# A change to a kernel

A Trainium2 kernel in raw Bass. Each change is traced through the code before it is run; then its result is given, and at the end why.

## The inputs

From the reference program:

~~~python
D_MODEL = 1024
BATCH = 1
SEQ = 512
DEPTH = 1
MLSTM_HEADS = 4
MLSTM_HEAD_DIM = D_MODEL // MLSTM_HEADS
MLSTM_WIDTH = MLSTM_HEADS * MLSTM_HEAD_DIM
MLSTM_CONV = 4
MLSTM_CHUNK = 128
ATTN_GROUPS = ((128, 1), (512, 4), (2048, 16))
ATTN_HEADS_PER_GROUP = 8
ATTN_HEAD_DIM = 64
ATTN_N_GROUPS = len(ATTN_GROUPS)
ATTN_HEADS = ATTN_N_GROUPS * ATTN_HEADS_PER_GROUP
ATTN_WIDTH = ATTN_HEADS * ATTN_HEAD_DIM
ATTN_OUT = ATTN_HEADS_PER_GROUP * ATTN_HEAD_DIM
ATTN_BLOCK = 128
N_BUCKETS = 32
MAX_DISTANCE = 2048
D_FF = -(-8 * D_MODEL // (3 * 256)) * 256
EPS = 1e-6
IN_SIZES = (MLSTM_WIDTH, MLSTM_WIDTH, MLSTM_WIDTH, 2 * MLSTM_HEADS, MLSTM_WIDTH,
            ATTN_WIDTH, ATTN_WIDTH, ATTN_WIDTH, 2 * D_MODEL)
IN_WIDTH = sum(IN_SIZES)
GLA_HEADS = 4
GLA_DK = 128
GLA_DV = 256
GLA_GATE_RANK = 16
GLA_TAU = 16.0
GLA_CHUNK = 64
NSA_HEADS = 8
NSA_GROUPS = 2
NSA_REP = NSA_HEADS // NSA_GROUPS
NSA_DH = 64
NSA_CMP_LEN = 32
NSA_CMP_STRIDE = 16
NSA_SLC_LEN = 64
def setup_inputs(seed=0):
    out = dict(first_inputs(seed))
    for name, value in second_inputs(seed + 1).items():
        if name != "x":
            out[name + "_2"] = value
    return out
def setup_inputs(seed=0):
    import zlib
    import numpy as np
    out = dict(_drawn_inputs(seed))
    spreads = {}
    factors = {'conv_b': 5.586, 'mlstm_norm_g': 4.632, 'nsa_cmp_pe_k_2': 29.98, 'norm_ffn_g': 3.435}
    for name, (base, spread) in spreads.items():
        noise = np.random.default_rng([zlib.crc32(name.encode()), seed]).standard_normal(out[name].shape)
        drawn = base * np.exp(spread * noise) if base else spread * noise
        out[name] = jnp.asarray(drawn.astype(out[name].dtype))
    for name, factor in factors.items():
        out[name] = (out[name] * factor).astype(out[name].dtype)
    return out
~~~

## The kernel

This version passes the check below. Parts that the changes do not touch are left out, as marked.

~~~python
import numpy as np
import concourse.bass as bass
from concourse import mybir
from contextlib import ExitStack
D = 1024
S = 512
DFF = 2816
NR = 3
NW = 3
FFN_PARTS = [(0, 8), (8, 16), (16, 22)]
EPS = 1e-6
NEG = -1e30
COLS = {}
_at = 0
for _name, _n in [("mix_g", 8), ("conv_w", 64), ("conv_b", 16), ("mnorm", 8), ("ffn_g", 8), ("final_g", 8),
                  ("pre2", 8), ("post2", 8), ("fpre2", 8), ("fpost2", 8), ("balpha", 4), ("glag", 2),
                  ("bif", 2), ("eps", 1), ("one", 1), ("nhalf", 8), ("pek", 16), ("pev", 16)]:
    COLS[_name] = _at
    _at += _n
# ... lines 20 to 26 stand in the diff
    _at += _n
NCON = _at
# ... lines 29 to 36 left out
    def add(name, j, k0=0, k=8):
# ... lines 38 to 88 left out
    return u
BUSY_DVE = ("qm", "km", "vm", "om", "qa", "ka", "va", "gb", "nq", "kc", "vc", "ks", "vs",
# ... lines 91 to 97 stand in the diff
SB = [2, 3, 4]
# ... lines 99 to 105 stand in the diff
    def __init__(self, sem, reached, by=1):
        self.sem, self.reached, self.by, self.n = sem, reached, by, 0
    def next(self, *name):
        self.n += self.by
        self.named(*name)
        return self.sem, self.by
# ... lines 112 to 116 left out
    def wait_ge(self, sem, value):
        if sem is not None and self.passed.get(id(sem), 0) < value:
            self.passed[id(sem)] = value
            self.eng.wait_ge(sem, value)
# ... lines 121 to 123 left out
class Order:
    def __init__(self):
        self.ring, self.taken, self.turn = [0, 1, 2, 3], 0, 0
        self.holder, self.bank, self.before, self.later = {}, {}, {}, []
        self.turns_apart, self.fresh = False, None
    def hold(self, bank, *key):
        self.bank[key], self.before[key] = bank, self.holder.get(bank)
        self.holder[bank] = key
    def sum_bank(self, *key):
        self.hold(self.ring[self.taken % len(self.ring)], *key)
        self.taken += 1
    def turn_bank(self, *key):
        self.hold(6 + self.turn % 2, *key)
        self.turn += 1
    def none(self, *a):
# ... lines 139 to 145 stand in the diff
    split_yg = compress_load = compress_blocks = compress = compress_out = none
    enter_nsa = nsa_scores = nsa_softmax = nsa_scale = nsa_turn = nsa_out = none
    few_scores = few_softmax = few_scale = few_turn = few_out = keep_yn = split_yn = none
    post_factor = post_norm = post_next = post_add = finish = none
class Fill:
# ... lines 151 to 169 left out
    def quarters(self, n):
        for _ in range(n):
            self.step()
            self.done += 1
# ... lines 174 to 187 left out
def flush(e, turns=True):
    settle(e)
    for _ in range(len(e.later)):
        what, i, part = e.later.pop(0)
        if what == "unit":
            name = UNITS[i][0]
            if name in TOKENS and part == 1:
                if not turns:
                    e.later.append((what, i, part))
                    continue
                e.turn_bank("tokens", i)
            e.after(i, part)
            if part < PARTS.get(name, 1):
                e.later.append(("unit", i, part + 1))
        elif what == "decay":
            e.decay(i, part)
            if part < 2:
                e.later.append(("decay_on", i, part + 1))
        elif what == "decay_on":
            e.later.append(("decay", i, part))
        elif what == "log_sigmoids":
            e.log_sigmoids_end(i)
            if i == 0:
                e.decay(0, 0)
                e.later.append(("decay_on", 0, 1))
            if i < 3:
                e.later.append(("log_sigmoids", i + 1, 1))
        elif what == "yg":
            e.split_yg(i)
        elif what == "final":
            e.final_norm(i)
            if i < 7:
                e.later.append(("final", i + 1, 1))
def flush_all(e):
    while e.later:
        flush(e)
def ahead(e, i):
    if i + 2 < len(UNITS):
        e.split(i + 2)
    settle(e)
    if i + 5 < len(UNITS):
        e.load(i + 5)
# ... lines 230 to 236 left out
def evict(e, i):
    e.evict(i)
    if UNITS[i][0] == "gr":
        e.fresh = i
    if UNITS[i][0] in PARTS or UNITS[i][:1] + UNITS[i][2:3] == ("down", 16):
        e.later.append(("unit", i, 1))
def unit(e, i):
    nk = UNITS[i][3]
    ahead(e, i)
    e.sum_bank("sum", i)
    if nk == 6:
        e.products(i, range(6))
    else:
        e.products(i, range(nk // 2))
        flush(e, not e.turns_apart)
        e.products(i, range(nk // 2, nk))
    flush(e, not e.turns_apart)
    evict(e, i)
# ... lines 255 to 322 left out
def lead_first(e):
# ... lines 324 to 339 left out
    ahead(e, 3)
    e.ones()
# ... lines 342 to 348 stand in the diff
    evict(e, 1)
    e.sum_bank("sum", 4)
# ... lines 351 to 354 left out
    ahead(e, 5)
    e.gates_2()
# ... lines 357 to 378 stand in the diff
        n = (6, 8, 8, 11)[h]
        fill = Fill(e, range(at, at + n), 1)
        at += n
# ... lines 382 to 388 stand in the diff
        fill.quarters(6)
        e.normed(h)
# ... lines 391 to 393 left out
            mlstm_scores(e, 4)
        fill.drain(h == 3)
# ... lines 396 to 403 stand in the diff
    if h < 4:
        for x in range(3):
# ... lines 406 to 419 left out
def attention_blocks(e):
    items = [(hp, b) for hp in range(4) for b in range(4)]
    at, e.turns_apart = unit_of("qa", 1), True
    for m, (hp, b) in enumerate(items):
        if b == 0:
            n = 9 if hp < 3 else 8
            fill = Fill(e, range(at, at + n), 4 if hp < 3 else 7)
# ... lines 427 to 488 left out
    at = unit_of("gate" + sfx)
# ... lines 490 to 499 left out
    at = unit_of("small2")
# ... lines 501 to 569 left out
    at = unit_of("mg")
    items = [(i, *x) for i in range(4) for x in [(), *NSA_PARTS]]
    fill = Fill(e, range(at, at + 24), len(items) + 1.5)
# ... lines 573 to 593 left out
    for m, it in enumerate(items):
# ... lines 595 to 632 left out
def program(e):
# ... lines 634 to 639 left out
    post(e, "post2")
# ... lines 641 to 647 stand in the diff
    ALU = mybir.AluOpType
    ACT = mybir.ActivationFunctionType
    AX = mybir.AxisListType.X
    with ExitStack() as ctx:
# ... lines 652 to 654 left out
        HH = sb("HH", [128, 8, 512], r32)
        HL = sb("HL", [128, 8, 512], r32)
        AH = sb("AH", [128, 8, 512], r32)
        AL = sb("AL", [128, 8, 512], r32)
        RAW = sb("RAW", [128, NR, 1024])
        WH = sb("WH", [128, NW, 1024], r32)
        WL = sb("WL", [128, NW, 1024], r32)
        C = sb("C", [128, NCON])
        COL = sb("COL", [128, NCOL])
        AR = sb("AR", [128, 20224])
        PS = ctx.enter_context(nc.psum_tensor("PS", [128, 8, 512], f32))
        RB = sb("RB", [128, 512])[:, :]
        VT = sb("VT", [128, 512])
# ... lines 668 to 671 left out
        def signal(name, by=1):
            s = Signal(ctx.enter_context(nc.semaphore(name)), reached, by)
            signals.append(s)
            return s
        def at(*name):
            return reached[name] if counted else reached.get(name, (None, 0))
# ... lines 678 to 684 left out
        pe_done = {n: signal("pe_" + n) for n in ("norm", "mlstm", "attn", "gla", "nsa")}
        act_done = {n: signal("act_" + n) for n in ("norm", "mlstm", "attn", "ffn", "gla", "nsa")}
        dve_done = {n: signal("dve_" + n) for n in ("norm", "mlstm", "attn", "ffn", "gla", "nsa")}
        pool_done = {n: signal("pool_" + n) for n in ("norm", "mlstm", "ffn", "gla")}
        raw_in = [signal(f"raw_in{i}", 16) for i in range(NR)]
# ... lines 690 to 695 stand in the diff
        V = A = T = G = S = Mute()
        def f(ap):
            return ap.bitcast(f32)
# ... lines 699 to 705 stand in the diff
            return con("ident", 0, n, 0, n)
        def part(a, n):
            assert a + n <= 20224
            return AR[:, a:a + n]
        def parts(a, *sizes):
            out = []
            for n in sizes:
# ... lines 713 to 718 stand in the diff
            dims = [list(ap.ap[0])] + ([list(outer)] if outer else []) + [[-1, n]]
            return bass.AP(ap.tensor, ap.offset + start, dims)
        def wide(x, n):
            return bass.AP(x.tensor, x.offset, [list(x.ap[0]), [1, x.shape[1]], [0, n]])
        def spread_column(x, n=128):
# ... lines 724 to 733 stand in the diff
        wo = [0, 512, 896, 1152]
# ... lines 735 to 739 left out
        strips, own, e_x, t_x, share, low, norm_x = (shr[:, a:b] for a, b in (
            (0, 64), (64, 128), (128, 144), (64, 80), (144, 160), (0, 8), (8, 16)))
# ... lines 742 to 746 left out
        BLK = [part(0, 992), part(1024, 992)]
# ... lines 748 to 752 left out
        qe, ke, kdt, gv = [qe0, qe1], [ke0, ke1], [kdt0, kdt1], [gv0, gv1]
# ... lines 754 to 760 left out
        glam = con("glam").bitcast(i32)
# ... lines 762 to 799 left out
        def gate_tile(i):
            name, j, k0, nk = UNITS[i]
# ... lines 802 to 807 stand in the diff
            return ap.rearrange("p (r u) -> p u r", r=4)
# ... lines 809 to 816 left out
            return acc if n == 0 else (a, b)[n % 2]
# ... lines 818 to 824 stand in the diff
                return (xc[:, 0:512] if hp == 0 else VT[:, :]), heads_of(SLOT[hp % 2][:, o:o + 512])
            if name == "gk":
# ... lines 827 to 830 left out
        class Sync(Order):
            def start(s):
# ... lines 833 to 843 left out
                S.dma_start(C[:, n:NCON], con_d[:, n:NCON]).then_inc(*con_rest_in.next("con_rest"))
            def load(s, i):
                name, j, k0, nk = UNITS[i]
                if i >= NR:
                    sp.wait_ge(*at("lo", i - NR))
                d = S.dma_start(RAW[:, i % NR, 0:nk * 128], wst_d[i, :, 0:nk * 128])
                d.then_inc(*raw_in[i % NR].next("raw", i))
            def store_vectors(s):
# ... lines 852 to 857 stand in the diff
            def load_bias(s, hp):
                if hp > 1:
                    sp.wait_ge(*at("free", "qk", hp - 2, 3, 0))
                for i in (0, 1):
                    for g, a, n in ((2, 0, 128), (1, 128, 128), (0, 256, 256)):
                        src = bass.AP(scr_d.tensor, scr_d.offset + (g * 32 + 2 * hp + i) * 384, [[1, 128], [1, n]])
                        d = S.dma_start(BI[hp % 2][:, 512 * i + a:512 * i + a + n], src)
                        d.then_inc(*bias_in[hp % 2].next("bias", hp, i, g))
# ... lines 866 to 884 left out
        class Tensor(Order):
            def free(s, *key):
                if s.before[key]:
                    pe.wait_ge(*at("free", *s.before[key]))
            def products(s, i, ks):
                name, j, k0, nk = UNITS[i]
                XH, XL, x = moving(name, k0)
                out = PS[:, s.bank["sum", i], :]
                for k in ks:
                    wh, wl = WH[:, i % NW, k * 128:(k + 1) * 128], WL[:, i % NW, k * 128:(k + 1) * 128]
                    if k == 0:
                        s.free("sum", i)
                        pe.wait_ge(*at("lo", i))
                    pe.wait_ge(*at(x, "lo", k))
                    T.matmul(out, wh, XH[:, k, :], start=k == 0, stop=False)
                    T.matmul(out, wh, XL[:, k, :], start=False, stop=False)
                    m = T.matmul(out, wl, XH[:, k, :], start=False, stop=k == nk - 1)
                    if k == nk - 1:
                        m.then_inc(*unit_sum.next("unit", i))
# ... lines 904 to 928 left out
            def spread(s, norm, what="spread", c=0, root=None):
# ... lines 930 to 936 left out
                t.then_inc(*pe_done["norm"].next(what, norm))
# ... lines 938 to 940 left out
            def post_factor(s, name):
# ... lines 942 to 948 stand in the diff
                if name == "small2":
                    pe.wait_ge(*at("tanh", i))
                    for n in range(4):
                        t = T.transpose(PS[:, b, 24 * n:24 * n + 24], gts[0:24, n * 128:(n + 1) * 128], ident(24))
                else:
                    src, dst = unit_tokens(i)
# ... lines 955 to 958 left out
            def bias_vector(s, g):
# ... lines 960 to 964 left out
                t.then_inc(*pe_done["mlstm"].next("vector_sum", g))
            def gate_columns(s):
# ... lines 967 to 970 left out
                for q in range(4):
# ... lines 972 to 999 stand in the diff
                for t_ in range(4):
# ... lines 1001 to 1009 stand in the diff
                pe.wait_ge(*at("normed", h, 3))
                s.free("hm", h, j)
# ... lines 1012 to 1014 left out
                t.then_inc(*pe_done["mlstm"].next("hm_turned", h, j))
# ... lines 1016 to 1140 left out
            def nsa_scores(s, it):
                i, n, branches = it
                W = 128 * (n + 1)
# ... lines 1144 to 1201 left out
        class Scalar(Order):
# ... lines 1203 to 1248 left out
            def evict(s, i):
                name, j, k0, nk = UNITS[i]
                if name in ("om", "ga", "gb", "mg", "mn"):
                    act.wait_ge(*at("free", "sum", i))
                    x = gate_tile(i)
                    A.activation(x, x, ACT.Tanh, scale=0.5).then_inc(*act_done["attn"].next("tanh", i))
                elif name == "small2":
                    act.wait_ge(*at("free", "sum", i))
                    t = A.activation(gts[0:24, :], gts[0:24, :], ACT.Tanh, scale=0.5)
                    t.then_inc(*act_done["attn"].next("tanh", i))
                elif name == "out":
                    act.wait_ge(*at("free", "sum", i))
                    s.scaled_hi("h2", AH, j, XT[:, j, :], col("ffn_g", j))
                    s.square("n2", j, XT[:, j, :])
                elif name in ("gate", "gate2"):
                    act.wait_ge(*at("free", "sum", i))
                    x = ffn_tile(name, j, 0)
                    A.activation(x, x, ACT.Silu, scale=1.0).then_inc(*act_done["ffn"].next("silu", i))
                elif name in ("up", "up2"):
                    x, X, a = ("f", HH, j // 8 * 8) if name == "up" else ("f2", AH, j // 8 * 8)
                    act.wait_ge(*at("free", "sum", i))
                    t = A.activation(X[:, j - a, :], ffn_tile(name, j, 2), ACT.Copy, scale=1.0)
                    t.then_inc(*act_done["ffn"].next(f"{x}{a}", "hi", j - a))
                elif name == "out2":
                    act.wait_ge(*at("unit", i))
                    s.square("post2", j, PS[:, s.bank["sum", i], :])
                elif name == "down2" and k0 == 16:
                    act.wait_ge(*at("free", "sum", i))
                    s.square("fpost2", j, OT2[:, j, :])
            def after(s, i, p):
# ... lines 1279 to 1285 stand in the diff
                    s.square("n3", j, XT[:, j, :])
                    s.square("n4", j, XT[:, j, :], col("final_g", j))
# ... lines 1288 to 1291 left out
            def gates_log(s):
                act.wait_ge(*at("gate_abs"))
                t = A.activation(r2, r2, ACT.Exp, scale=-1.0)
                t.then_inc(*act_done["mlstm"].next("gate_exp"))
                act.wait_ge(*at("gate_exp"))
                t = A.activation(r2, r2, ACT.Ln, bias=col("one", 0, 0, 4))
                t.then_inc(*act_done["mlstm"].next("gate_ln"))
            def gates_2(s):
# ... lines 1300 to 1328 stand in the diff
                    t = A.activation(hm[:, t_ * 256:(t_ + 1) * 256], PS[:, s.bank["numer", h, t_], 0:256], ACT.Copy,
                                     scale=stat[:, t_:t_ + 1])
                    t.then_inc(*act_done["mlstm"].next("free", "numer", h, t_))
            def split_ya(s, h):
                for j in (0, 1):
                    act.wait_ge(*at("free", "hm", h, j))
                    t = A.activation(AH[:, 2 * h + j, :], ya[j], ACT.Copy, scale=1.0)
                    t.then_inc(*act_done["mlstm"].next("ya", "hi", 2 * h + j))
# ... lines 1337 to 1441 left out
        class Vector(Order):
# ... lines 1443 to 1500 left out
            def evict(s, i):
# ... lines 1502 to 1585 left out
                elif name in ("kc", "vc", "ks", "kw"):
                    dst = {"kc": NKC, "vc": NVC, "ks": NKS, "kw": NKW}[name]
# ... lines 1588 to 1608 left out
                    t.then_inc(*dve_done["mlstm"].next("conv", i, q))
            def after(s, i, p):
# ... lines 1611 to 1623 stand in the diff
                    V.tensor_scalar(x, x, 0.5, 0.5, ALU.mult, ALU.add).then_inc(*dve_done["attn"].next("gate", i))
# ... lines 1625 to 1628 left out
                elif name in ("pb", "pn"):
                    x, XH, XL, src = ("mt", HH, HL, MG3) if name == "pb" else ("mt2", AH, AL, NM3)
                    s.rest_of(x, XH, XL, j, src[:, j, :])
                elif name == "gr":
                    x = rr[:, j % 2 * 512:j % 2 * 512 + 512]
                    dve.wait_ge(*at("tanh", i))
                    t = V.scalar_tensor_tensor(out=x, in0=th2, scalar=1.0, in1=x, op0=ALU.add, op1=ALU.mult)
                    t.then_inc(*dve_done["gla"].next("gate", i))
                elif name == "small2":
                    dve.wait_ge(*at("turned", i))
                    t = V.tensor_scalar(GT[:, :], PS[:, s.bank["tokens", i], 0:96], 0.5, 0.5, ALU.mult, ALU.add)
                    t.then_inc(*dve_done["gla"].next("free", "tokens", i))
                else:
                    s.kept(i, name, j)
# ... lines 1643 to 1650 stand in the diff
                    dve.wait_ge(*at("across", j - 2, 1))
                dve.wait_ge(*at("turned", i))
# ... lines 1653 to 1660 stand in the diff
                s.scaled(2, r0, 0, 4).then_inc(*dve_done["mlstm"].next("gate_i"))
                s.scaled(2, r1, 32, 36).then_inc(*bank_read.next("free", "sum", 2))
                dve.wait_ge(*at("gate_i"))
                V.tensor_scalar(r0, r0, col("bif", 0, 0, 4), None, ALU.add, ALU.bypass).then_inc(
                    *dve_done["mlstm"].next("gate_i2"))
                dve.wait_ge(*at("free", "sum", 2))
                V.tensor_scalar(r1, r1, col("bif", 1, 0, 4), None, ALU.add, ALU.bypass).then_inc(
# ... lines 1668 to 1672 left out
            def gates_2(s):
# ... lines 1674 to 1678 left out
                V.tensor_tensor_scan(r2, r3, r1, 0.0, ALU.mult, ALU.add).then_inc(*dve_done["mlstm"].next("gate_b"))
                dve.wait_ge(*at("gate_b"))
                V.tensor_tensor(r0, r0, r2, ALU.subtract).then_inc(*dve_done["mlstm"].next("gate_a"))
                dve.wait_ge(*at("gate_a"))
                V.tensor_tensor_scan(r1, r3, r0, 0.0, ALU.mult, ALU.max).then_inc(*dve_done["mlstm"].next("gate_M"))
                dve.wait_ge(*at("gate_M"))
                V.tensor_tensor(r2, r2, r1, ALU.add).then_inc(*dve_done["mlstm"].next("gate_m"))
            def gate_columns(s):
                b = s.bank["columns",]
# ... lines 1688 to 1698 stand in the diff
                for t_ in range(4):
                    x, a = SCORES[t_]
                    n, o = 512 - 128 * t_, wo[t_]
                    dve.wait_ge(*at("scored", h, 3 if x == 1 else t_))
                    dve.wait_ge(*at("exp", h, t_))
                    t = V.scalar_tensor_tensor(out=WT[:, o:o + n], in0=PS[:, s.bank["scores", h, x], a:a + n],
                                               scalar=1.0 / 64.0, in1=WT[:, o:o + n], op0=ALU.mult, op1=ALU.mult)
# ... lines 1706 to 1711 stand in the diff
                dve.wait_ge(*at("summed", h, 3))
# ... lines 1713 to 1716 left out
                V.tensor_tensor(d, d, den, ALU.max).then_inc(*dve_done["mlstm"].next("divisor_2", h))
# ... lines 1718 to 1727 left out
            def normed(s, h):
# ... lines 1729 to 1733 left out
            def gated(s, h, j):
                dve.wait_ge(*at("hm_turned", h, j))
                dve.wait_ge(*at("gate", unit_of("om", 2 * h + j)))
                t = V.scalar_tensor_tensor(out=ya[j], in0=PS[:, s.bank["hm", h, j], :], scalar=col("mnorm", 2 * h + j),
                                           in1=so[:, j * 512:(j + 1) * 512], op0=ALU.mult, op1=ALU.mult)
                t.then_inc(*dve_done["mlstm"].next("free", "hm", h, j))
            def split_ya(s, h):
# ... lines 1741 to 1949 left out
                    V.scalar_tensor_tensor(out=Sc[:, 124 * hd:124 * hd + 124], in0=con("bc"),
                                           scalar=float(2.0 ** -(it[0] + 4 * hd + 1)), in1=PS[:, SB[hd], 0:124],
                                           op0=ALU.mult, op1=ALU.add).then_inc(
                        *dve_done["nsa"].next("free", "nqk", it, hd))
# ... lines 1954 to 2003 left out
        class Pool(Order):
# ... lines 2005 to 2021 left out
            def after(s, i, p):
                name, j, k0, nk = UNITS[i]
# ... lines 2024 to 2029 stand in the diff
                t.then_inc(*pool_done["norm"].next("root", norm))
            def two_folds(s):
                pool.wait_ge(*at("free", "fold", "n4"))
                t = G.tensor_tensor(RC[:, 0:8], RC[:, 0:8], col("nhalf", 0, n=8), ALU.pow)
                t.then_inc(*pool_done["norm"].next("roots"))
# ... lines 2035 to 2037 left out
            def evict(s, i):
                name, j, k0, nk = UNITS[i]
                if name in ("out", "out2"):
                    s.add_up({"out": "n2", "out2": "post2"}[name], j)
                elif name in ("gate", "gate2"):
                    pool.wait_ge(*at("free", "spread", norm_of(name)))
                    pool.wait_ge(*at("silu", i))
                    t = G.tensor_tensor(ffn_tile(name, j, 1), ffn_tile(name, j, 0), RB, ALU.mult)
                    t.then_inc(*pool_done["ffn"].next("silu2", i))
                elif name == "down2" and k0 == 16:
                    s.add_up("fpost2", j)
            def rms(s, dst, src, scale, done, *name):
                G.tensor_scalar(dst, src, scale, EPS, ALU.mult, ALU.add).then_inc(*done.next(*name, "mean"))
                pool.wait_ge(*at(*name, "mean"))
                G.tensor_tensor(dst, dst, col("nhalf", 0, n=dst.shape[1]), ALU.pow).then_inc(*done.next(*name))
            def numerators(s, h):
# ... lines 2054 to 2063 left out
        sp = pe = act = dve = pool = Waits(Mute())
# ... lines 2065 to 2069 left out
        V, A, T, G, S = nc.vector, nc.scalar, nc.tensor, nc.gpsimd, nc.sync
        sp, act, pool, dve, pe = Waits(S), Waits(A), Waits(G), Waits(V), Waits(T)
        block = ctx.enter_context(nc.Block())
        @block.sync
        def _(eng):
            program(Sync())
        @block.scalar
        def _(eng):
            program(Scalar())
        @block.gpsimd
        def _(eng):
            program(Pool())
        @block.vector
        def _(eng):
            program(Vector())
        @block.tensor
        def _(eng):
            program(Tensor())
def constant_tables():
    con = np.zeros((128, NCON), np.float32)
    p = np.arange(128)
# ... lines 2091 to 2098 stand in the diff
    for n in range(4):
        t = 128 * n + p[:, None]
# ... lines 2101 to 2147 left out
    for i, (name, j, k0, nk) in enumerate(order):
# ... lines 2149 to 2180 left out
def kernel(**inputs):
# ... lines 2182 to 2184 left out
    con, oh = constant_tables()
# ... lines 2186 to 2203 left out
    f32 = mybir.dt.float32
    aps = [nc.dram_tensor(n, arrays[n].shape, f32, kind="ExternalInput").ap()
# ... lines 2206 to 2212 stand in the diff
~~~

## The check

Each version is built for the chip and then run in the instruction-level simulator with its race detector on. The run must end, and the outputs must be finite and agree with the reference within bounds. A version can fail by a data race, a semaphore race, a deadlock, NaN or inf, wrong values, a read of memory that it has not written, or a refusal by the build. The simulator fills memory that was never written with NaN and refuses most reads of bytes that still belong to an earlier tile.

## Change 1, to the kernel above

~~~diff
--- before.py
+++ after.py
@@ -20,7 +20,7 @@
 NCOL = _at
 CON = {}
 _at = 0
-for _name, _n in [("ident", 128), ("mean", 1), ("big", 128), ("sel", 512), ("ba", 512), ("bc", 124),
+for _name, _n in [("ident", 128), ("mean", 1), ("big", 128), ("ba", 512), ("bc", 124),
                   ("m01", 124), ("glam", 128), ("unfold", 128), ("strip", 4),
                   ("residue", 4)]:
     CON[_name] = _at
@@ -91,7 +91,7 @@
             "kw", "vw", "mg", "pg", "mn", "pb", "pn")
 UNITS = unit_order()
 AT = {(n, j, k0): i for i, (n, j, k0, nk) in enumerate(UNITS)}
-PARTS = {"qm": 2, "km": 2, "vm": 1, "om": 1, "va": 1, "ga": 1, "gb": 1, "pb": 1, "small2": 1, "gk": 1, "gv": 1,
+PARTS = {"qm": 3, "km": 3, "vm": 2, "om": 1, "va": 1, "ga": 1, "gb": 1, "pb": 1, "small2": 1, "gk": 1, "gv": 1,
          "gr": 1, "vs": 1, "vw": 1, "mg": 1, "mn": 1, "pn": 1}
 TOKENS = ("vm", "va", "gk", "gv", "vs", "vw", "small2")
 LS_ROWS = [0, 64, 96, 0]
@@ -99,7 +99,10 @@
 OB = 5
 NSA_PARTS = [(0, (0, 1)), (3, (0,)), (3, (1,)), (2, (0,)), (2, (1,)), (1, (0, 1))]
 def lo_on_pool(i):
-    return i % 2 == 1 and i > 1 and UNITS[i][0] in BUSY_DVE
+    return i in (6, 8) or i % 2 == 1 and i > 1 and UNITS[i][0] in BUSY_DVE
+def low_on_pool(i):
+    name, j, k0, nk = UNITS[i]
+    return name == "qm" or j % 2 == 0
 def unit_of(name, j=0, k0=0):
     return AT[(name, j, k0)]
 class Signal:
@@ -139,7 +142,7 @@
         pass
     activate = start = load = split = products = evict = after = fold = spread = none
     ones = gates_1 = gates_log = gates_2 = bias_vector = store_vectors = gate_columns = none
-    spread_max = scores = weights = numerators = normed = gated = split_ya = none
+    load_max = add_diagonal = scores = weights = weights_hi = weights_lo = numerators = normed = gated = split_ya = none
     enter_attention = load_bias = attention_scores = attention_softmax = attention_turn = attention_out = none
     choose_strips = unfold = shares = split_yb = enter_ffn = two_folds = two_spreads = fold_part = enter_gla = log_sigmoids = log_sigmoids_log = log_sigmoids_end = none
     decay = final_norm = gla_scores = gla_updates = gla_states = gla_outs = gla_scaled = gla_gated = none
@@ -342,7 +345,8 @@
     e.gates_1()
     e.sum_bank("sum", 3)
     e.products(3, range(4))
-    flush_all(e)
+    flush(e)
+    flush(e)
     e.products(3, range(4, 8))
     ahead(e, 4)
     e.gates_log()
@@ -357,22 +361,31 @@
     flush(e, False)
     evict(e, 4)
     e.sum_bank("sum", 5)
-    e.products(5, range(4))
+    e.products(5, range(8))
+    ahead(e, 6)
     flush(e, False)
-    e.products(5, range(4, 8))
     flush(e, False)
     evict(e, 5)
 def mlstm(e):
     e.turns_apart = True
     lead_first(e)
     for i in range(6, 9):
-        unit(e, i)
+        if i > 6:
+            ahead(e, i)
+        e.sum_bank("sum", i)
+        e.products(i, range(4))
+        flush(e, False)
+        e.products(i, range(4, 8))
+        flush(e, False)
+        evict(e, i)
         e.turn_bank("vector", i - 6)
         e.bias_vector(i - 6)
+    e.load_max((0, 1, 2))
     e.store_vectors()
     e.turns_apart = False
     e.turn_bank("columns")
     e.gate_columns()
+    e.load_max((3,))
     e.ring = [0, 1]
     at = 9
     for h in range(4):
@@ -382,7 +395,11 @@
         mlstm_scores(e, h)
         fill.quarters(4)
         e.weights(h)
-        fill.quarters(12 if h else 8)
+        fill.quarters(1)
+        e.weights_hi(h)
+        fill.quarters(3)
+        e.weights_lo(h)
+        fill.quarters(8 if h else 4)
         for t in range(4):
             e.hold((*SB, OB)[t], "numer", h, t)
         e.numerators(h)
@@ -396,8 +413,8 @@
         e.turns_apart = False
 def mlstm_scores(e, h):
     if h < 4:
-        e.turn_bank("max", h)
-        e.spread_max(h)
+        flush(e, False)
+        e.add_diagonal(h)
     if h:
         e.turn_bank("hm", h - 1, 0)
         e.gated(h - 1, 0)
@@ -641,7 +658,7 @@
     ffn(e, "2", "n5")
     post(e, "fpost2")
     e.finish()
-def build(nc, xT_d, wst_d, con_d, col_d, relb_d, oh_d, wa2_d, w1_d, w2_d, out_d, scr_d):
+def build(nc, xT_d, wst_d, con_d, col_d, relb_d, oh_d, wa2_d, w1_d, w2_d, out_d, scr_d, mx_d):
     f32 = mybir.dt.float32
     r32 = mybir.dt.float32r
     i32 = mybir.dt.int32
@@ -690,6 +707,7 @@
         x_in = [signal(f"x_in{i}", 16) for i in range(5)]
         con_in, con_rest_in, col_in, table_in, vector_out = (
             signal(n, 16) for n in ("con_in", "con_rest_in", "col_in", "table_in", "vector_out"))
+        max_out, max_in = signal("max_out", 16), [signal(f"max_in{h}", 16) for h in range(4)]
         bias_in = [signal(f"bias_in{i}", 16) for i in range(2)]
         wa2_in, w1_in, w2_in = signal("wa2_in", 16), signal("w1_in", 16), signal("w2_in", 16)
         out_done = [signal(f"out_done{i}", 16) for i in range(2)]
@@ -699,7 +717,7 @@
         def col(name, j=0, p0=0, p1=128, n=1):
             return COL[p0:p1, COLS[name] + j:COLS[name] + j + n]
         def con(name, a=0, b=None, p0=0, p1=128):
-            n = {"ident": 128, "big": 128, "mean": 1, "sel": 512, "ba": 512, "bc": 124, "m01": 124, "glam": 128,
+            n = {"ident": 128, "big": 128, "mean": 1, "ba": 512, "bc": 124, "m01": 124, "glam": 128,
                  "unfold": 128, "strip": 4, "residue": 4}[name]
             return C[p0:p1, CON[name] + a:CON[name] + (n if b is None else b)]
         def ident(n=128):
@@ -713,6 +731,8 @@
                 out.append(part(a, n))
                 a += n
             return out
+        def r(ap):
+            return ap.bitcast(r32)
         def heads_of(ap, t=4):
             return ap.rearrange("p (t e) -> p t e", t=t)
         def backwards(ap, start, n, outer=None):
@@ -724,10 +744,15 @@
             return bass.AP(x.tensor, x.offset, [list(x.ap[0]), [0, n]])
         tab, oh, vecs = part(0, 24), part(24, 1152), part(1176, 1152)
         SLOT = [part(0, 4608), part(4608, 4608)]
-        (hq0, hq1, hk0, hk1, hv0, hv1, so, xc, yc, th_, Mb, Md, vm1, WT, hm, yf_m, acol, ecol, stat, r0, r1, r2,
+        (hqh, hql, hkh, hkl, hvh, hvl, so, xc, yc, th_, Mb, Md, vm1, WT, hm, yf_m, acol, ecol, stat, r0, r1, r2,
          r3) = parts(4608, 1024, 1024, 1024, 1024, 1028, 1028, 1024, 516, 512, 512, 512, 512, 512, 1280, 1024, 512,
                      16, 16, 64, 512, 512, 512, 512)
-        hq, hk, hv = [hq0, hq1], [hk0, hk1], [hv0, hv1]
+        (QH, QL, KH, KL), (VH, VL) = map(r, (hqh, hql, hkh, hkl)), (heads_of(r(x)) for x in (hvh, hvl))
+        th1, wh2, wl2 = parts(2328, 512, 256, 256)
+        TH = [th_, th1]
+        WTH = [AH[:, 6, :], AH[:, 7, 0:384], r(wh2), AH[:, 7, 384:512]]
+        WTL = [AL[:, 6, :], AL[:, 7, 0:384], r(wl2), AL[:, 7, 384:512]]
+        MX = [Mb, r3, r1, r0]
         r0, r1, r2, r3 = (x[0:4, :] for x in (r0, r1, r2, r3))
         var, rs_m = stat[:, 33:40:2], stat[:, 40:44]
         ya = [VT[:, :], hm[:, 0:512]]
@@ -802,6 +827,9 @@
             if name == "om":
                 return so[:, j % 2 * 512:j % 2 * 512 + 512]
             return {"ga": sgt, "gb": gb3[:, j, :], "mg": SGT, "mn": SN3[:, j, :]}[name]
+        CONVS = [i for i, u in enumerate(UNITS) if u[0] in ("qm", "km")]
+        def th_of(i):
+            return TH[CONVS.index(i) % 2]
         def ffn_tile(name, j, x):
             return (F2 if name[-1] == "2" else F1)[2 * x + j % 2]
         def by_residue(ap):
@@ -818,7 +846,7 @@
         def unit_tokens(i):
             name, j, k0, nk = UNITS[i]
             if name == "vm":
-                return (vm1 if j % 2 else yf_m), heads_of(hv[j // 2 % 2])[:, :, j % 2 * 128:j % 2 * 128 + 128]
+                return (vm1 if j % 2 else yf_m), VL[:, :, j % 2 * 128:j % 2 * 128 + 128]
             if name == "va":
                 g, hp = j // 4, j % 4
                 o = (3 * g + 2) * 512
@@ -852,6 +880,15 @@
                 sp.wait_ge(*at("free", "vector", 2))
                 d = S.dma_start(scr_d.rearrange("g h i -> h g i"), vecs[0:24, :].rearrange("p (g i) -> p g i", g=3))
                 d.then_inc(*vector_out.next("vectors"))
+            def load_max(s, hs):
+                sp.wait_ge(*at("max_out"))
+                for h in hs:
+                    if h == 2:
+                        sp.wait_ge(*at("gate_m"))
+                    elif h == 3:
+                        sp.wait_ge(*at("columns_turned"))
+                    row = bass.AP(mx_d.tensor, mx_d.offset + 512 * h, [[0, 128], [1, 512]])
+                    S.dma_start(MX[h], row).then_inc(*max_in[h].next("max", h))
             def enter_attention(s):
                 sp.wait_ge(*at("vectors"))
                 sp.wait_ge(*at("summed", 3, 3))
@@ -942,7 +979,7 @@
                 s.spread(name, "factor")
             def after(s, i, p):
                 name = UNITS[i][0]
-                if name not in TOKENS:
+                if name not in TOKENS or p > 1:
                     return
                 b = s.bank["tokens", i]
                 s.free("tokens", i)
@@ -972,28 +1009,21 @@
                     T.transpose(PS[:, b, 4 * q:4 * q + 4], r0[:, q * 128:(q + 1) * 128], ident(4))
                     t = T.transpose(PS[:, b, 16 + 4 * q:20 + 4 * q], r2[:, q * 128:(q + 1) * 128], ident(4))
                 t.then_inc(*pe_done["mlstm"].next("columns_turned"))
-            def spread_max(s, h):
-                b = s.bank["max", h]
-                s.free("max", h)
-                pe.wait_ge(*at("gate_M"))
-                pe.wait_ge(*at("con_rest"))
-                t = T.matmul(PS[:, b, :], con("sel", 128 * h, 128 * h + 128, 0, 4), r1, start=True, stop=True)
-                t.then_inc(*pe_done["mlstm"].next("max_spread", h))
             def scores(s, h, blocks):
-                q, k = hq[h % 2], hk[h % 2]
-                for c in (0, 1):
-                    pe.wait_ge(*at("mq", unit_of("qm", 2 * h + c)))
-                    pe.wait_ge(*at("mq", unit_of("km", 2 * h + c)))
                 for t_ in blocks:
                     x, a = SCORES[t_]
                     b, n = s.bank["scores", h, x], 512 - 128 * t_
                     s.free("scores", h, x)
                     for c in (0, 1):
-                        t = T.matmul(PS[:, b, a:a + n], k[:, c * 512 + t_ * 128:c * 512 + t_ * 128 + 128],
-                                     q[:, c * 512 + t_ * 128:c * 512 + 512], start=c == 0, stop=c == 1)
+                        keys, queries = (slice(c * 512 + t_ * 128, c * 512 + e_) for e_ in (t_ * 128 + 128, 512))
+                        pe.wait_ge(*at("m_lo", unit_of("qm", 2 * h + c)))
+                        pe.wait_ge(*at("m_hi", unit_of("km", 2 * h + c)))
+                        T.matmul(PS[:, b, a:a + n], KH[:, keys], QH[:, queries], start=c == 0, stop=False)
+                        T.matmul(PS[:, b, a:a + n], KH[:, keys], QL[:, queries], start=False, stop=False)
+                        pe.wait_ge(*at("m_lo", unit_of("km", 2 * h + c)))
+                        t = T.matmul(PS[:, b, a:a + n], KL[:, keys], QH[:, queries], start=False, stop=c == 1)
                     t.then_inc(*pe_done["mlstm"].next("scored", h, t_))
             def numerators(s, h):
-                v = heads_of(hv[h % 2])
                 pe.wait_ge(*at("ones"))
                 pe.wait_ge(*at("free", "tokens", unit_of("vm", 2 * h)))
                 pe.wait_ge(*at("free", "tokens", unit_of("vm", 2 * h + 1)))
@@ -1001,9 +1031,11 @@
                     b = s.bank["numer", h, t_]
                     s.free("numer", h, t_)
                     for x in range(t_ + 1):
-                        o = wo[x] + (t_ - x) * 128
-                        pe.wait_ge(*at("weights", h, x))
-                        t = T.matmul(PS[:, b, 0:257], WT[:, o:o + 128], v[:, x, :], start=x == 0, stop=x == t_)
+                        o = slice((t_ - x) * 128, (t_ - x) * 128 + 128)
+                        pe.wait_ge(*at("weights_lo", h, x))
+                        T.matmul(PS[:, b, 0:257], WTH[x][:, o], VH[:, x, :], start=x == 0, stop=False)
+                        T.matmul(PS[:, b, 0:257], WTH[x][:, o], VL[:, x, :], start=False, stop=False)
+                        t = T.matmul(PS[:, b, 0:257], WTL[x][:, o], VH[:, x, :], start=False, stop=x == t_)
                     t.then_inc(*pe_done["mlstm"].next("summed", h, t_))
             def gated(s, h, j):
                 b = s.bank["hm", h, j]
@@ -1279,7 +1311,23 @@
                 name, j, k0, nk = UNITS[i]
                 if name in ("qm", "km") and p == 1:
                     act.wait_ge(*at("conv", i, 3))
-                    A.activation(th_, yc, ACT.Tanh, scale=0.5).then_inc(*act_done["mlstm"].next("tanh", i))
+                    if CONVS.index(i) > 1:
+                        act.wait_ge(*at("m_lo", CONVS[CONVS.index(i) - 2]))
+                    A.activation(th_of(i), yc, ACT.Tanh, scale=0.5).then_inc(*act_done["mlstm"].next("tanh", i))
+                elif name in ("qm", "km") and p == 3:
+                    h, c = j // 2, slice(j % 2 * 512, j % 2 * 512 + 512)
+                    act.wait_ge(*at("m_full", i))
+                    if h:
+                        act.wait_ge(*at("scored", h - 1, 3))
+                    t = A.activation((QH if name == "qm" else KH)[:, c], th_of(i), ACT.Copy, scale=1.0)
+                    t.then_inc(*act_done["mlstm"].next("m_hi", i))
+                elif name == "vm" and p == 1:
+                    if j > 1:
+                        act.wait_ge(*at("summed", j // 2 - 1, 3))
+                    act.wait_ge(*at("turned", i))
+                    t = A.activation(VH[:, :, j % 2 * 128:j % 2 * 128 + 128], heads_of(PS[:, s.bank["tokens", i], :]),
+                                     ACT.Copy, scale=1.0)
+                    t.then_inc(*act_done["mlstm"].next("v_hi", i))
                 elif name == "down":
                     act.wait_ge(*at("free", "sum", i))
                     s.scaled_hi("h3", AH, j, XT[:, j, :], GG[:, j:j + 1])
@@ -1300,29 +1348,35 @@
                 act.wait_ge(*at("gate_m"))
                 t = A.activation(r2, r2, ACT.Exp, scale=-1.0)
                 t.then_inc(*act_done["mlstm"].next("gate_e"))
+                act.wait_ge(*at("gate_M"))
+                A.dma_start(mx_d, r1).then_inc(*max_out.next("max_out"))
             def bias_vector(s, g):
                 act.wait_ge(*at("vector_sum", g))
                 t = A.activation(vecs[0:24, g * 384:(g + 1) * 384], PS[0:24, s.bank["vector", g], 0:384], ACT.Copy,
                                  scale=1.0)
                 t.then_inc(*act_done["mlstm"].next("free", "vector", g))
-            def spread_max(s, h):
-                act.wait_ge(*at("max_spread", h))
-                t = A.activation(Mb, PS[:, s.bank["max", h], :], ACT.Copy, scale=1.0)
-                t.then_inc(*act_done["mlstm"].next("free", "max", h))
             def scores(s, h, blocks):
                 if len(blocks) == 1:
                     return
                 act.wait_ge(*at("free", "columns"))
                 act.wait_ge(*at("diagonal", h))
                 if h:
-                    act.wait_ge(*at("summed", h - 1, 3))
+                    act.wait_ge(*at("weights_lo", h - 1, 3))
                 for t_ in range(4):
                     n, o, bias = 512 - 128 * t_, wo[t_], acol[:, 4 * t_ + h:4 * t_ + h + 1]
                     t = A.activation(WT[:, o:o + 128], Md[:, 128 * t_:128 * t_ + 128], ACT.Exp, scale=-1.0, bias=bias)
                     if n > 128:
-                        act.wait_ge(*at("free", "max", h))
-                        t = A.activation(WT[:, o + 128:o + n], Mb[:, (t_ + 1) * 128:512], ACT.Exp, scale=-1.0, bias=bias)
+                        act.wait_ge(*at("max", h))
+                        t = A.activation(WT[:, o + 128:o + n], MX[h][:, (t_ + 1) * 128:512], ACT.Exp, scale=-1.0, bias=bias)
                     t.then_inc(*act_done["mlstm"].next("exp", h, t_))
+            def weights_hi(s, h):
+                if h:
+                    act.wait_ge(*at("summed", h - 1, 3))
+                for t_ in range(4):
+                    n, o = 512 - 128 * t_, wo[t_]
+                    act.wait_ge(*at("weights", h, t_))
+                    t = A.activation(WTH[t_], WT[:, o:o + n], ACT.Copy, scale=1.0)
+                    t.then_inc(*act_done["mlstm"].next("weights_hi", h, t_))
             def numerators(s, h):
                 act.wait_ge(*at("divisor", h))
                 for t_ in range(4):
@@ -1611,13 +1665,22 @@
                 name, j, k0, nk = UNITS[i]
                 if name in ("qm", "km"):
                     if p == 2:
-                        h, c = j // 2, j % 2
-                        dst = (hq if name == "qm" else hk)[h % 2][:, c * 512:(c + 1) * 512]
+                        x = th_of(i)
                         dve.wait_ge(*at("tanh", i))
-                        if h > 1:
-                            dve.wait_ge(*at("scored", h - 2, 3))
-                        t = V.scalar_tensor_tensor(out=dst, in0=th_, scalar=1.0, in1=yc, op0=ALU.add, op1=ALU.mult)
-                        t.then_inc(*dve_done["mlstm"].next("mq", i))
+                        t = V.scalar_tensor_tensor(out=x, in0=x, scalar=1.0, in1=yc, op0=ALU.add, op1=ALU.mult)
+                        t.then_inc(*dve_done["mlstm"].next("m_full", i))
+                    elif p == 3 and not low_on_pool(i):
+                        c = slice(j % 2 * 512, j % 2 * 512 + 512)
+                        dve.wait_ge(*at("m_hi", i))
+                        t = V.tensor_tensor(KL[:, c], th_of(i), f(KH[:, c]), ALU.subtract)
+                        t.then_inc(*dve_done["mlstm"].next("m_lo", i))
+                elif name == "vm":
+                    if p == 2:
+                        c = slice(j % 2 * 128, j % 2 * 128 + 128)
+                        dve.wait_ge(*at("v_hi", i))
+                        t = V.tensor_tensor(VL[:, :, c], heads_of(PS[:, s.bank["tokens", i], :]), f(VH[:, :, c]),
+                                            ALU.subtract)
+                        t.then_inc(*dve_done["mlstm"].next("free", "tokens", i))
                 elif name in ("om", "ga", "gb", "mg", "mn"):
                     x = gate_tile(i)
                     dve.wait_ge(*at("tanh", i))
@@ -1643,8 +1706,6 @@
             def kept(s, i, name, j):
                 if name == "va":
                     s.slot_free(j % 4)
-                elif name == "vm" and j > 3:
-                    dve.wait_ge(*at("summed", j // 2 - 2, 3))
                 elif name == "gv" and j > 3:
                     dve.wait_ge(*at("across", j // 2 - 2, 1))
                 elif name == "gk" and j > 1:
@@ -1653,8 +1714,8 @@
                 t = V.tensor_copy(unit_tokens(i)[1], heads_of(PS[:, s.bank["tokens", i], :]))
                 t.then_inc(*dve_done["mlstm"].next("free", "tokens", i))
             def ones(s):
-                for v in hv:
-                    t = V.memset(heads_of(v)[:, :, 256:257], 1.0)
+                V.memset(VH[:, :, 256:257], 1.0)
+                t = V.memset(VL[:, :, 256:257], 0.0)
                 t.then_inc(*dve_done["mlstm"].next("ones"))
                 V.memset(tab[32:33, :], NEG).then_inc(*dve_done["mlstm"].next("neg"))
             def gates_1(s):
@@ -1688,11 +1749,13 @@
                 dve.wait_ge(*at("columns_turned"))
                 V.tensor_copy(acol, PS[:, b, 0:16])
                 V.tensor_copy(ecol, PS[:, b, 16:32]).then_inc(*dve_done["mlstm"].next("free", "columns"))
-            def spread_max(s, h):
+            def add_diagonal(s, h):
                 big = con("big")
                 dve.wait_ge(*at("con_rest"))
-                dve.wait_ge(*at("free", "max", h))
-                V.tensor_tensor(heads_of(Md), heads_of(Mb),
+                dve.wait_ge(*at("max", h))
+                if h:
+                    dve.wait_ge(*at("exp", h - 1, 3))
+                V.tensor_tensor(heads_of(Md), heads_of(MX[h]),
                                 bass.AP(big.tensor, big.offset, [list(big.ap[0]), [0, 4], [1, 128]]), ALU.add).then_inc(
                     *dve_done["mlstm"].next("diagonal", h))
             def weights(s, h):
@@ -1706,6 +1769,12 @@
                     t.then_inc(*dve_done["mlstm"].next("weights", h, t_))
                     if t_ != 1:
                         dve_done["mlstm"].named("free", "scores", h, x)
+            def weights_lo(s, h):
+                for t_ in range(4):
+                    n, o = 512 - 128 * t_, wo[t_]
+                    dve.wait_ge(*at("weights_hi", h, t_))
+                    t = V.tensor_tensor(WTL[t_], WT[:, o:o + n], f(WTH[t_]), ALU.subtract)
+                    t.then_inc(*dve_done["mlstm"].next("weights_lo", h, t_))
             def numerators(s, h):
                 d, b = stat[:, 0:4], s.bank["numer", h, 0]
                 den, e = PS[:, b:b + 4, 256], ecol[:, h:16:4]
@@ -2024,6 +2093,12 @@
                 if name == "down":
                     s.add_up("n3", j)
                     s.add_up("n4", j)
+                elif name in ("qm", "km") and p == 3 and low_on_pool(i):
+                    c = slice(j % 2 * 512, j % 2 * 512 + 512)
+                    XH, XL = (QH, QL) if name == "qm" else (KH, KL)
+                    pool.wait_ge(*at("m_hi", i))
+                    t = G.tensor_tensor(XL[:, c], th_of(i), f(XH[:, c]), ALU.subtract)
+                    t.then_inc(*pool_done["mlstm"].next("m_lo", i))
             def fold(s, norm):
                 pool.wait_ge(*at("free", "fold", norm))
                 t = G.tensor_tensor(RC[:, 0:4], RC[:, 0:4], col("nhalf", 0, n=4), ALU.pow)
@@ -2091,8 +2166,6 @@
     con[:, CON["ident"]:CON["ident"] + 128] = np.eye(128)
     con[:, CON["big"]:CON["big"] + 128] = np.where(p[None, :] < p[:, None], 1e30, 0.0)
     con[:, CON["mean"]:CON["mean"] + 1] = 1.0 / 1024
-    for h in range(4):
-        con[h, CON["sel"] + 128 * h:CON["sel"] + 128 * h + 128] = 1.0
     dist = 384 + p[:, None] - np.arange(512)[None, :]
     con[:, CON["ba"]:CON["ba"] + 512] = np.where(dist >= 0, -dist, NEG)
     end = 16 * np.arange(31) + 31
@@ -2206,7 +2279,8 @@
            for n in ("xT", "wst", "con", "col", "relb", "oh", "wa2", "w1", "w2")]
     out = nc.dram_tensor("out", (128, 8, 512), f32, kind="ExternalOutput").ap()
     scr = nc.dram_tensor("scr", (3, 24, 384), f32, kind="Internal").ap()
-    build(nc, *aps, out, scr)
+    mx = nc.dram_tensor("mx", (4, 512), f32, kind="Internal").ap()
+    build(nc, *aps, out, scr, mx)
     r = run_bass_kernel_spmd(nc, [arrays], core_ids=[0])
     y = r.results[0]["out"]
     return np.ascontiguousarray(y.transpose(1, 0, 2).reshape(1024, 512).T)[None]
~~~

### Trace

1. Hunks in order.
 - Constants: "sel" goes. `PARTS` rises to 3 for qm/km and 2 for vm. `lo_on_pool` adds units 6 and 8; `low_on_pool` is new.
 - Order: new method names in `none`; two flushes replace `flush_all`; `ahead(e, 6)` moves; `mlstm` gains `load_max`, and its loop over h gains `weights_hi` and `weights_lo`.
 - Memory: DRAM `mx_d`; semaphores `max_out` and `max_in0..3`; QH/QL/KH/KL/VH/VL, TH, WTH/WTL and MX laid over AR, AH and AL.
 - Engines: Sync broadcasts the max; Tensor uses three products per term; Scalar makes highs; Vector and Pool make lows.

2. Names. `load_max`, `add_diagonal`, `weights_hi` and `weights_lo` are all bound to `none`, so engines without a version skip them. `spread_max` loses its definitions and its printed call. "mq" loses its producer; the printed readers in `scores` go too. The conv part of `Vector.evict` is left out, so its waits cannot be seen.

3. Layout. `vecs` is 1176..2328. th1 is 2328..2840, wh2 2840..3096 and wl2 3096..3352. WTH widths are 512, 384, 256 and 128, matching n = 512-128t. The two pieces in AH row 7 are 0:384 and 384:512, disjoint. The list starting at 4608 keeps its sizes; hqh ends at 5632 and hvl at 10760. `heads_of` on 1028 columns gives [4, 257].

4. Does the max row reach MX safely? Scalar waits "gate_M", then sends r1[0:4] to `mx_d` with `max_out`. Sync waits "max_out" before any broadcast, so the DRAM write has landed. MX[1] = r3: its printed scan readers end by gate_M, already behind `max_out`. MX[2] = r1: still read by `V.tensor_tensor(r2, r2, r1, ALU.add)`, and Sync waits "gate_m". MX[3] = r0: transposed by PE, and Sync waits "columns_turned". MX is built before the `x[0:4, :]` slicing, so each entry has 128 partitions. Source dims [[0,128],[1,512]] repeat only the source, which is allowed.

5. Can Sync hang there? `load_max((0, 1, 2))` stands before `store_vectors`; it waits on the gate chain issued in the lead. `load_max((3,))` follows `gate_columns` in program order, and PE's transposes need no max row. No cycle appears.

6. TH rotation. With two flushes per unit, conv c gets parts 1 and 2, then part 3 on the flush after c+1's evict. Part 1 of c+2 is queued behind that. Its wait `at("m_lo", CONVS[... - 2])` therefore names work whose m_hi is earlier on ScalarE. Some lead flushes are left out; the visible ones give conv 0 two parts before `evict(e, 1)`, so yc has been consumed by VectorE's part 2.

7. QH/KH are now single. Part 3 waits `at("scored", h - 1, 3)`; the lows wait "m_hi", so they inherit it. PE waits m_lo for the query, m_hi for the key, then m_lo for the key before KL. VectorE reads th after its own m_full write only by way of m_hi, a real semaphore chain. The Pool version waits likewise.

8. V is single too. vm part 1 waits `at("summed", j // 2 - 1, 3)`. Could ScalarE reach that before `weights_hi(h)`, closing a cycle? Fill sizes 6, 8, 8, 11 fit q,q,v,k,k,v for head 1, then for each 8 the same six with two om units among them; `unit_order` is not shown. Under that order the first vm of head 1 is the third unit, evicted at quarter 12, where its part 1 is only queued for a later flush, and numerators(0) stands after 4+1+3+4 = 12. For h=1 the first vm is the fourth unit, evicted at quarter 16, and numerators(1) stands after 4+1+3+8 = 16. The wait comes after numerators, so PE can progress.

9. vm's PSUM bank. `turn_bank` happens at part 1 only and PE returns for `p > 1`. "free tokens" now comes from VectorE's part 2, after v_hi. Before the two hm turn banks, `flush(e, False)` runs pending second parts and defers only first parts. Head 0's vm needs two flushes before VectorE's `numerators`, and 12 quarters are available.

10. Weights. Md is rewritten after "exp", h-1, 3. WT is rewritten after "weights_lo", h-1, 3, which is behind both readers. WTH waits "summed", h-1, 3, and WTL waits weights_hi. PE waits weights_lo for each x. AH/AL rows 6 and 7 are later written for ya of head 3: `split_ya` waits "free hm", reached through normed and `at("summed", h, 3)`. Any pre-mLSTM use of AH is not visible.

11. Does SLOT[0], 0..4608, overwrite wh2/wl2 during head 3? The last fill of 11 would be om,om plus nine attention units. About four units end before numerators(3). The va formula puts group 1's v at 2560; with q and k before it, the units touching 2328..3352 fall late. VectorE's evictions then follow its own `dve.wait_ge(*at("summed", h, 3))`. The exact order is in omitted lines.

12. Accumulation. Each score block runs c=0 start through c=1 stop, six matmuls. t=1 and t=3 share a bank one after another, and the later start clears bits without changing finished data. Numerators start at x=0 and stop at x=t_. VH column 256 is 1 and VL's is 0, so the denominator gets WTH+WTL once. The dropped low×low term is small.

13. Legality. Pool touches only SBUF. VectorE's VL subtraction has one PSUM and one SBUF input. The numerators are float32r with 257 columns and a row stride of 257; the Trainium skill does not say whether an odd float32r width is refused. This stays a residual risk.

14. `ahead(e, 6)` splits unit 8 into slot 2, shared with unit 5. All of `products(5, range(8))` is issued first, so the wait for its sum can be met. The loop skips a second `ahead` at 6.

15. Weighing: no printed line gives a certain fault. The riskiest access is the single VH buffer, closed by the "summed" wait placed after numerators; next are the odd 257-column float32r matmul and the early overlays. The forecast is a pass.

Verdict before the run: it passes the check (chance of passing: 62 in 100).

### Result

The version was refused by the build.

~~~text
AssertionError: memset: ap has dtype dt.float32r, which MEMSET cannot write (the compiler back end fails NEFF generation with NCC_IXCG864, an ISA check); memset a float32 bitcast of the access pattern instead, ap.bitcast(dt.float32), which fills it with the constant's float32 bits (a float32r matmul truncates the low 12 mantissa bits of whatever the tile holds)
  line 652, in program: mlstm(e)
  line 371, in mlstm: lead_first(e)
  line 344, in lead_first: e.ones()
  line 1717, in ones: V.memset(VH[:, :, 256:257], 1.0)
~~~

## Why change 1 failed

Another version passed the same check. Against the failing version (the hunks that bear on the fault; 2 others are left out):

~~~diff
--- before.py
+++ after.py
@@ -744,14 +745,16 @@
             return bass.AP(x.tensor, x.offset, [list(x.ap[0]), [0, n]])
         tab, oh, vecs = part(0, 24), part(24, 1152), part(1176, 1152)
         SLOT = [part(0, 4608), part(4608, 4608)]
-        (hqh, hql, hkh, hkl, hvh, hvl, so, xc, yc, th_, Mb, Md, vm1, WT, hm, yf_m, acol, ecol, stat, r0, r1, r2,
-         r3) = parts(4608, 1024, 1024, 1024, 1024, 1028, 1028, 1024, 516, 512, 512, 512, 512, 512, 1280, 1024, 512,
+        (_, _, _, _, _, _, so, xc, yc, th_, Mb, Md, vm1, WT, hm, yf_m, acol, ecol, stat, r0, r1, r2,
+         r3) = parts(4608, 1024, 1024, 1024, 1024, 1032, 1032, 1024, 516, 512, 512, 512, 512, 512, 1280, 1024, 512,
                      16, 16, 64, 512, 512, 512, 512)
-        (QH, QL, KH, KL), (VH, VL) = map(r, (hqh, hql, hkh, hkl)), (heads_of(r(x)) for x in (hvh, hvl))
-        th1, wh2, wl2 = parts(2328, 512, 256, 256)
+        QH, QL, KH, KL = (rounded(4608 + 1024 * n, 1024) for n in range(4))
+        VH, VL = (heads_of(rounded(8704 + 1032 * n, 1032)) for n in range(2))
+        th1 = part(2328, 512)
+        wh2, wl2 = (rounded(2840 + 256 * n, 256) for n in range(2))
         TH = [th_, th1]
-        WTH = [AH[:, 6, :], AH[:, 7, 0:384], r(wh2), AH[:, 7, 384:512]]
-        WTL = [AL[:, 6, :], AL[:, 7, 0:384], r(wl2), AL[:, 7, 384:512]]
+        WTH = [AH[:, 6, :], AH[:, 7, 0:384], wh2, AH[:, 7, 384:512]]
+        WTL = [AL[:, 6, :], AL[:, 7, 0:384], wl2, AL[:, 7, 384:512]]
         MX = [Mb, r3, r1, r0]
         r0, r1, r2, r3 = (x[0:4, :] for x in (r0, r1, r2, r3))
         var, rs_m = stat[:, 33:40:2], stat[:, 40:44]
@@ -1033,9 +1036,9 @@
                     for x in range(t_ + 1):
                         o = slice((t_ - x) * 128, (t_ - x) * 128 + 128)
                         pe.wait_ge(*at("weights_lo", h, x))
-                        T.matmul(PS[:, b, 0:257], WTH[x][:, o], VH[:, x, :], start=x == 0, stop=False)
-                        T.matmul(PS[:, b, 0:257], WTH[x][:, o], VL[:, x, :], start=False, stop=False)
-                        t = T.matmul(PS[:, b, 0:257], WTL[x][:, o], VH[:, x, :], start=False, stop=x == t_)
+                        T.matmul(PS[:, b, 0:258], WTH[x][:, o], VH[:, x, :], start=x == 0, stop=False)
+                        T.matmul(PS[:, b, 0:258], WTH[x][:, o], VL[:, x, :], start=False, stop=False)
+                        t = T.matmul(PS[:, b, 0:258], WTL[x][:, o], VH[:, x, :], start=False, stop=x == t_)
                     t.then_inc(*pe_done["mlstm"].next("summed", h, t_))
             def gated(s, h, j):
                 b = s.bank["hm", h, j]
@@ -1714,8 +1717,10 @@
                 t = V.tensor_copy(unit_tokens(i)[1], heads_of(PS[:, s.bank["tokens", i], :]))
                 t.then_inc(*dve_done["mlstm"].next("free", "tokens", i))
             def ones(s):
-                V.memset(VH[:, :, 256:257], 1.0)
-                t = V.memset(VL[:, :, 256:257], 0.0)
+                one = col("one")
+                one = bass.AP(one.tensor, one.offset, [list(one.ap[0]), [0, 4], [0, 2]])
+                V.tensor_scalar(VH[:, :, 256:258], one, 1.0, None, ALU.mult, ALU.bypass)
+                t = V.tensor_scalar(VL[:, :, 256:258], one, 0.0, None, ALU.mult, ALU.bypass)
                 t.then_inc(*dve_done["mlstm"].next("ones"))
                 V.memset(tab[32:33, :], NEG).then_inc(*dve_done["mlstm"].next("neg"))
             def gates_1(s):
~~~

The message names the fault: `V.memset(VH[:, :, 256:257], 1.0)` writes a float32r access pattern, which MEMSET cannot write. The type comes from the change. `def r(ap): return ap.bitcast(r32)` is applied to `hvh` and `hvl`, so VH and VL are float32r views over the float32 tensor AR. The build stops when `lead_first` calls `e.ones()`, before the mLSTM loop. The next line, `t = V.memset(VL[:, :, 256:257], 0.0)`, has the same form and would meet the same rule; the message did not reach it.

The earlier passing kernel also filled this column with memset: `V.memset(heads_of(v)[:, :, 256:257], 1.0)`. There `hv` held plain float32 parts of AR, and that type protected it.

The repair builds VH and VL through `rounded`, whose definition is not printed (that they stay float32r is inferred), and changes the instruction: `V.tensor_scalar(VH[:, :, 256:258], one, 1.0, None, ALU.mult, ALU.bypass)`, and the same with 0.0 for VL. The refused opcode is gone and an arithmetic instruction writes the constants, so this is a cure and does not merely silence the check. The rule comes from the message.

On a chip. The build refuses this version, so no program exists and nothing reaches a chip.

The trace in hindsight. Step 13 went wrong. Under "Legality" it tested Pool's memory access and the inputs of the VL subtraction, but no step took `V.memset(VH[:, :, 256:257], 1.0)` as an instruction with an output type. Step 12 used its result, "VH column 256 is 1 and VL's is 0", and so assumed that the fill was legal. The printed code set the question: `r` bitcasts to `r32`, VH is built through it, and the old memset wrote float32. A retyped operand under an unchanged opcode calls for the write-type rule of MEMSET. An open risk belonged there.

Step 13's other worry was `PS[:, b, 0:257]` with float32r operands. The passing version does not have it: it uses `0:258`, with 1032 columns per buffer, or 258 per block. The build stopped before those matmuls, so whether 257 would be refused is not run. Step 15's "no printed line gives a certain fault" is false. The recount of step 3's offsets holds.

To carry over. When a change turns a float32 buffer into a float32r view, list every instruction that writes it, constant fills included, and check each opcode against the new output type. MEMSET cannot write float32r.
